# A change to a kernel

A Trainium2 kernel in raw Bass. Each change is traced through the code before it is run; then its result is given, and at the end why.

## The inputs

From the reference program:

~~~python
D_MODEL = 2048
BATCH = 1
SEQ = 256
DEPTH = 1
GRID_W = 64
D_ATTN = D_MODEL // 2
HEAD_DIM = 128
N_ATTN_HEADS = D_ATTN // HEAD_DIM
WIN_R = 8
WIN_C = 16
D_REC = D_MODEL - D_ATTN
REC_BLOCKS = 8
REC_BLOCK_W = D_REC // REC_BLOCKS
CONV_W = 4
C_RG = 8.0
D_IN_PROJ = 3 * D_ATTN + 2 * D_REC
D_FF = -(-8 * D_MODEL // (3 * 256)) * 256
D_PLE = 256
EPS = 1e-6
NEG_INF = -1e9
GLA_HEADS = 4
GLA_DK = 64
GLA_DV = 128
GLA_GATE_RANK = 16
GLA_TAU = 16.0
GLA_CHUNK = 64
DIL_HEADS = 12
DIL_PATTERNS = ((128, 1), (512, 4), (2048, 16))
ROPE_THETA = 500000.0
ROPE_DIM = HEAD_DIM // 4
MASK_VALUE = -1e30
PEER_HEADS = 8
PEER_NKEYS = 128
PEER_NEXPERTS = PEER_NKEYS * PEER_NKEYS
PEER_QDIM = 256
PEER_TOPK = 16
PEER_TOKEN_BLOCK = 128
GLA_QK_W = GLA_HEADS * GLA_DK
GLA_V_W = GLA_HEADS * GLA_DV
DIL_W = DIL_HEADS * HEAD_DIM
MIX_W = GLA_V_W + DIL_W
IN_SPLITS = (GLA_QK_W, GLA_QK_W, GLA_V_W, GLA_GATE_RANK, GLA_GATE_RANK, GLA_V_W, DIL_W, DIL_W, DIL_W)
IN_W = sum(IN_SPLITS)
def setup_inputs(seed=0):
    out = dict(first_inputs(seed))
    for name, value in second_inputs(seed + 1).items():
        if name != "x":
            out[name + "_2"] = value
    return out
def setup_inputs(seed=0):
    import zlib
    import numpy as np
    out = dict(_drawn_inputs(seed))
    spreads = {}
    factors = {'rpb': 4.123,
     'b_rg_a': 8.0,
     'b_rg_i': 8.0,
     'g_attn_out': 3.862,
     'g_rec_out': 3.746,
     'g_mix_post': 2.938,
     'g_ffn_pre': 3.043,
     'g_ffn_post': 3.99,
     'g_ple_pre': 7.586,
     'g_ple_post': 4.067,
     'norm1_g_2': 5.567,
     'gla_up_f_2': 3.262,
     'gla_bias_f_2': 6.991,
     'gla_up_b_2': 3.577,
     'gla_bias_b_2': 7.076,
     'gla_out_g_2': 25.692,
     'q_norm_g_2': 8.0,
     'k_norm_g_2': 8.0,
     'norm2_g_2': 33.68}
    for name, (base, spread) in spreads.items():
        noise = np.random.default_rng([zlib.crc32(name.encode()), seed]).standard_normal(out[name].shape)
        drawn = base * np.exp(spread * noise) if base else spread * noise
        out[name] = jnp.asarray(drawn.astype(out[name].dtype))
    for name, factor in factors.items():
        out[name] = (out[name] * factor).astype(out[name].dtype)
    return out
~~~

## The kernel

This version passes the check below. Parts that the changes do not touch are left out, as marked.

~~~python
import numpy as np
import concourse.bass as bass
from concourse import mybir
from contextlib import ExitStack
F32 = mybir.dt.float32
F32R = mybir.dt.float32r
U32 = mybir.dt.uint32
BF16 = mybir.dt.bfloat16
ALU = mybir.AluOpType
ACT = mybir.ActivationFunctionType
AX = mybir.AxisListType
P = 128
T = 256
TT = T // P
D = 2048
# ... lines 16 to 19 left out
NCH = 512
# ... lines 21 to 30 left out
ROUND0, _n = {}, 0
for _name, _pieces in STAGES:
    ROUND0[_name] = _n // 4
# ... lines 34 to 36 left out
def after(name, pieces):
    return 4 * ROUND0[name] + pieces
# ... lines 39 to 50 left out
NCONS = _n
def shape_constants():
# ... lines 53 to 60 left out
    half = 16
# ... lines 62 to 67 left out
    key, query = lane[:, None], lane[None, :]
# ... lines 69 to 79 left out
def build(nc, stream, cols, cons, band, dil, x, rpb, w_gates, gains, p_t, w_gd, up_fb,
          qk_gain, qk_cols, sub_keys, spill, out):
    ctx = ExitStack()
    with ctx:
        def sem(name):
            return ctx.enter_context(nc.semaphore(name))
# ... lines 86 to 89 left out
        cons_sb = place("cons_sb", [P, NCONS], 0)
# ... lines 91 to 104 left out
        W_AT = RING_AT + 40960
# ... lines 106 to 114 left out
        def con(name, *dims):
            o, w = CONS[name]
            return cons_sb[:, o:o + w]
        def col(name, i, n=1):
# ... lines 119 to 124 stand in the diff
        loaded = [sem(f"loaded{k}") for k in range(4)]
        hi_done, unit_used, half_used = sem("hi_done"), sem("unit_used"), sem("half_used")
        lo_done = [sem(f"lo_done{k}") for k in range(4)]
        free_d, free_a = sem("free_d"), sem("free_a")
        x_hi, x_lo = sem("x_hi"), sem("x_lo")
        dch, ach = sem("dve_chain"), sem("act_chain")
# ... lines 131 to 136 stand in the diff
        rx_done, dg_done, rr_done, rbc_done = (sem(n) for n in (
            "rx_done", "diagonal_done", "rows_done", "rbc_done"))
        gate_raw = sem("gate_raw")
        spilled, got_h = sem("spilled"), sem("got_h")
        h_new, ss_done, ms_done, rms_done, xn_done, tr_done = (sem(n) for n in (
            "h_new", "ss_done", "ms_done", "rms_done", "xn_done", "tr_done"))
        conv_done, gates_done, tanh_done, decay_done, z_done, sqrt_done = (
            sem(n) for n in ("conv_done", "gates_done", "tanh_done", "decay_done", "z_done",
                             "sqrt_done"))
        soft_e, soft_c = sem("soft_e"), sem("soft_c")
        at_s, at_b, at_m, at_e, at_p, at_t, at_c, at_o, at_f = (sem(n) for n in (
            "scores_done", "bias_added", "max_done", "exp_done", "probs_ready", "probs_turned",
            "probs_copied", "heads_done", "heads_copied"))
        mo_sq, mo_sum, mo_ms, mo_rt, mo_ready = (sem(n) for n in (
            "mo_sq", "mo_sum", "mo_ms", "mo_rt", "mo_ready"))
        scan_done, mo_made = sem("scan_done"), sem("mo_made")
        act_post, prod_done = sem("act_post"), sem("prod_done")
        p_hi, p_lo = sem("p_hi"), sem("p_lo")
        sig_done, ple_free, pz_squared = sem("sig_done"), sem("ple_free"), sem("pz_squared")
        hid_hi = sem("hid_hi")
        first_done, h_half = sem("first_done"), sem("h_half")
        last_tt, h_tt = sem("last_tt"), sem("h_tt")
        bank_done = sem("bank_done")
        gate_summed, up_summed, down_summed = (sem(n) for n in (
            "gate_summed", "up_summed", "down_summed"))
        out_stored = sem("out_stored")
        g_pe, g_dve, g_act = sem("gla_pe"), sem("gla_dve"), sem("gla_act")
        qk_reduced, qk_ms, qk_rt, qk_ready, q_turned, k_turned, q_copied, k_copied = (
            sem(n) for n in ("qk_reduced", "qk_ms", "qk_rt", "qk_ready",
                             "q_turned", "k_turned", "q_copied", "k_copied"))
        got_dil, got_keys = sem("got_dil"), sem("got_keys")
        lists_read = sem("lists_read")
        key_scores, route_m, route_e, route_ready, route_turned, routed = (
            sem(n) for n in ("key_scores", "route_m", "route_e", "route_ready", "route_turned",
                             "routed"))
        hot_done, gmat_done = sem("hot_done"), sem("gmat_done")
        act_gated = sem("act_gated")
        gate_split = sem("gate_split")
        gated_done, hh_done, hl_done = sem("gated_done"), sem("hh_done"), sem("hl_done")
        fin_done = sem("fin_done")
# ... lines 177 to 204 left out
        gbc = place("gbc", [P, D], W_AT + 32768)
# ... lines 206 to 213 left out
        EMB, PLE = (0, 2), (1, 3)
# ... lines 215 to 227 left out
        WARM = 312
# ... lines 229 to 323 left out
        def inc_at(d, c, half):
            nth = 1 if (d, c) in ((0, 2), (1, 1)) else 0
            return ps[:, 4 + c % 2 + 2 * nth, half * T:(half + 1) * T]
# ... lines 327 to 332 left out
            return tr_slot(4 * QK_HALF[which][h // 4] + h % 4)
# ... lines 334 to 343 stand in the diff
                    sp.dma_start(raw[:, k, :], stream[bass.ds(i * 4 + k, 1)].rearrange(
                        "a p n -> p (a n)")).then_inc(loaded[k], 16)
            for n, b in enumerate((0, 1, 2, 3, 4, 6, 5, 7)):
                sp.wait_ge(fin_done, n + 1)
                tt, c = out_part(b)
                sp.dma_start(out[tt * P:(tt + 1) * P, c * NCH:(c + 1) * NCH],
                             hx_end[:, tt, c * NCH:(c + 1) * NCH]).then_inc(out_stored, 16)
# ... lines 351 to 368 left out
        def _(act):
            chain = Chain(act, ach)
            act.dma_start(cons_sb[:, 0:P], cons[:, 0:P]).then_inc(got_ident, 16)
# ... lines 372 to 375 left out
            def take_hi(i, k, first=False):
# ... lines 377 to 379 left out
                if not first:
                    act.wait_ge(unit_used, i * 4 + (k - 3))
# ... lines 382 to 386 left out
            def x_split(n, gain, *kbs):
                for kb in kbs:
                    act.wait_ge(tr_done, 16 * n + kb + 1)
                    nc.scalar.activation(xh[:, kb, :], tr_slot(kb % 8), ACT.Copy,
                                         scale=col(gain, kb)).then_inc(x_hi, 1)
# ... lines 392 to 402 left out
            def x_root(n):
                act.wait_ge(ms_done, n + 1)
                if n < 4:
                    nc.scalar.activation(st(RT, 2), st(MS, 2), ACT.Sqrt).then_inc(rms_done, 1)
# ... lines 407 to 412 left out
            def norm(n, gain, following):
# ... lines 414 to 418 left out
                else:
                    take_hi(0, 0, True)
                    act.dma_start(cons_sb[:, P:], cons[:, P:]).then_inc(got_const, 16)
# ... lines 422 to 466 left out
            def root(z):
# ... lines 468 to 470 left out
                nc.scalar.activation(t_ps, (t_z0, t_z1)[z][:], ACT.Sqrt).then_inc(sqrt_done, 1)
# ... lines 472 to 505 left out
            def mo_root(branch):
                act.wait_ge(mo_ms, branch + 1)
                nc.scalar.activation(mo_r[:, branch, :], mo_r[:, branch, :], ACT.Sqrt)\
                    .then_inc(mo_rt, 1)
            def mo_split(branch, r0=None):
                src, to, kb0 = ((xc, xrec[:, :, 0, :], 8), (attn_t, xh, 0))[branch]
                for n in range(8):
                    act.wait_ge(mo_ready, 2 + n // 2 if branch else 1)
                    nc.scalar.activation(to[:, n, :], src[:, n, :], ACT.Copy,
                                         scale=col("g_mo", kb0 + n)).then_inc(x_hi, 1)
# ... lines 516 to 554 left out
            take_ahead(r0 + 1, 2, 3)
            mo_root(1)
# ... lines 557 to 563 stand in the diff
                def squares(where):
                    pair = where % 2
                    if where >= 2:
                        act.wait_ge(free_a, a0 + where - 1)
                    for tt in range(TT):
                        if where == 3 and tt == 0:
                            act.wait_ge(last_tt, 1 + (name == "down"))
                        elif where == 3 or tt == 0:
                            act.wait_ge(unit_used, after(name, ends[where]))
# ... lines 573 to 576 left out
                return squares
            squares = post_squares("out1")
# ... lines 579 to 584 stand in the diff
            squares(3)
            def post_root(n, squared, value):
                act.wait_ge(act_post, 2 * n + 1)
                act.wait_ge(squared, value)
                for tt in range(TT):
                    ins = nc.scalar.activation(st(RT + tt), st(SSP + 4 * tt + 3), ACT.Sqrt,
# ... lines 591 to 615 left out
            act.dma_start(gbc[:], gains[1]).then_inc(got_gain, 16)
# ... lines 617 to 619 left out
            for c in range(4):
# ... lines 621 to 624 left out
                if c == 3:
                    act.wait_ge(unit_used, after("down", 66 + 3))
# ... lines 627 to 633 left out
            take_ahead(ROUND0["gate"], 0, 1)
            squares(3)
            post_root(1, free_a, 60)
# ... lines 637 to 648 stand in the diff
                for tt in range(TT):
                    act.wait_ge(ple_free, 2 * c + tt + 1)
# ... lines 651 to 658 left out
            for c in range(4):
# ... lines 660 to 663 left out
                for u in range(9 * c + 4, 9 * c + 9):
                    take_hi(r0 + u // 4, u % 4)
                    if u == 8:
                        act.wait_ge(h_new, 8)
                        act.dma_start(gbc[:], gains[2]).then_inc(got_gain, 16)
# ... lines 669 to 672 left out
                if c == 2:
                    act.wait_ge(got_in2, 64)
# ... lines 675 to 680 stand in the diff
            def log_sigmoid_parts():
                act.wait_ge(g_pe, 2)
# ... lines 683 to 699 left out
            def silu_r():
                act.wait_ge(unit_used, after("in2", 24))
# ... lines 702 to 706 left out
            def qk_squares(c):
                act.wait_ge(unit_used, after("in2", 32 + 8 * c))
# ... lines 709 to 722 left out
            def o_root():
                act.wait_ge(g_dve, 10)
                nc.scalar.activation(st(GRT, 8), st(GRT, 8), ACT.Sqrt).then_inc(g_act, 1)
# ... lines 726 to 730 left out
            def gla_hi():
                for kb in range(4):
                    act.wait_ge(g_pe, 8 + kb)
                    nc.scalar.activation(xg[:, kb, 0, :], tr_slot(kb), ACT.Copy,
                                         scale=col("g_gla", kb)).then_inc(x_hi, 1)
# ... lines 736 to 835 left out
            act.wait_ge(unit_used, after("peer_down", 255))
# ... lines 837 to 854 left out
        def _(dve):
# ... lines 856 to 890 left out
            def first_block(name, b):
                if b < 3:
                    dve.wait_ge(first_done, 3 * ("in1", "ffn", "in2", "query").index(name) + b + 1)
                else:
                    dve.wait_ge(unit_used, after(name, 8))
            def block_sum(b, to):
                if b < 4:
                    first_block("in1", b)
                else:
                    dve.wait_ge(unit_used, after("in1", 2 * b + 2))
# ... lines 901 to 903 left out
            for n in range(8):
                block_sum(n, xr(n)[:, 2:258]).then_inc(free_d, 1)
                dve.wait_ge(free_d, n + 1)
# ... lines 907 to 961 left out
            def v_copy(c):
                dve.wait_ge(unit_used, after("in1", 40 + 8 * c))
# ... lines 964 to 966 left out
                ins.then_inc(free_d, 1)
            def qk_copy(m):
# ... lines 969 to 972 left out
                ins.then_inc(free_d, 1)
# ... lines 974 to 1011 left out
            def attend(n0, heads, slots, bias_of, times):
# ... lines 1013 to 1034 left out
                def second(h):
                    n = n0 + h
                    dve.wait_ge(at_e, n + 1)
                    sm, si = SM + 2 * (h % 4), SI + 2 * (h % 4)
                    if times is not None:
                        for qt in range(TT):
                            chain.inc(V.scalar_tensor_tensor(
                                out=p_sb_[:, h % 2, qt], in0=p_sb_[:, h % 2, qt], scalar=1.0,
                                in1=times[:, qt], op0=ALU.mult, op1=ALU.mult,
                                accum_out=st(sm + qt)))
                        chain.wait()
                    link(V.reciprocal(st(si, 2), st(sm, 2)))
                    for qt in range(TT):
                        ins = V.tensor_scalar(p_sb_[:, h % 2, qt], p_sb_[:, h % 2, qt],
                                              st(si + qt), None, ALU.mult)
                        if qt == 0:
                            chain.inc(ins)
# ... lines 1052 to 1059 stand in the diff
                if h:
                    link(ins)
                    ins = V.tensor_tensor(sq_sum[:], sq_sum[:], sq_one[:], ALU.add)
                if h < HEADS1 - 1:
                    link(ins)
                else:
                    ins.then_inc(mo_sq, 1)
            def mo_mean(branch):
# ... lines 1068 to 1078 stand in the diff
                    [P, n.stop - n.start, T]), ALU.mult).then_inc(mo_ready, 1)
            def mo_lo(branch, blocks):
                src, to, kb0 = ((xc, xrec, 8), (attn_t, xx, 0))[branch]
                for n in blocks:
                    dve.wait_ge(mo_ready, 2 + n // 2 if branch else 1)
                    dve.wait_ge(x_hi, 16 + 8 * branch + n + 1)
                    V.scalar_tensor_tensor(out=to[:, n, 1, :], in0=src[:, n, :],
                                           scalar=col("g_mo", kb0 + n),
                                           in1=to[:, n, 0, :].bitcast(F32), op0=ALU.mult,
                                           op1=ALU.subtract).then_inc(x_lo, 1)
            first, second = attend(0, HEADS1, at1, lambda h: bias[:, h], None)
# ... lines 1090 to 1101 left out
            second(1)
            qk_copy(5)
            banded(2)
            for h in range(2, HEADS1):
                if h < HEADS1 - 1:
                    qk_copy(2 * h + 2)
                if h == 2:
# ... lines 1109 to 1129 stand in the diff
            mo_times(1, slice(6, 8))
            mo_lo(1, range(4, 8))
# ... lines 1132 to 1140 left out
            def post_chunk(c):
                for tt in range(TT):
                    ins = V.tensor_tensor(y[:, tt, c * NCH:(c + 1) * NCH],
                                          ps[:, 2 * (c % 2) + tt, :],
                                          gbc[:, c * NCH:(c + 1) * NCH], ALU.mult)
                    if tt == 0:
# ... lines 1147 to 1154 stand in the diff
                        dve.wait_ge(p_hi, 1)
                        V.tensor_tensor(p_l[:], p_sb[:], p_h[:].bitcast(F32), ALU.subtract)\
# ... lines 1157 to 1159 left out
            def post(n, frees, gain, rows, last_chunk=False):
                dve.wait_ge(free_d, frees - last_chunk)
                dve.wait_ge(act_post, 2 * n + 2)
                link(V.reciprocal(st(RI, 2), st(RT, 2)))
                def h_chunk(c):
                    for tt in range(TT):
                        v = hx[:, tt, c * NCH:(c + 1) * NCH]
                        ins = V.scalar_tensor_tensor(
                            out=v, in0=y[:, tt, c * NCH:(c + 1) * NCH], scalar=st(RI + tt), in1=v,
# ... lines 1169 to 1171 left out
                        elif tt == 0:
                            chain.inc(ins)
# ... lines 1174 to 1179 stand in the diff
                else:
                    h_chunk(1)
# ... lines 1182 to 1184 left out
                if last_chunk:
                    chain.wait()
                    dve.wait_ge(free_d, frees)
# ... lines 1188 to 1195 left out
            def hidden(f, s, first=False):
                if first:
                    first_block("ffn", 2 * f)
                else:
                    dve.wait_ge(unit_used, f * 4 + after("ffn", 2))
# ... lines 1201 to 1207 left out
                else:
                    dve.wait_ge(unit_used, f * 4 + after("ffn", 4))
# ... lines 1210 to 1220 left out
                V.tensor_tensor(hid_l[:, bass.ds(f, 1), :].rearrange("p a t -> p (a t)")
# ... lines 1222 to 1224 left out
                                ALU.subtract).then_inc(free_d, 1)
                dve.wait_ge(free_d, f + 31)
            hidden(0, 0, True)
            hidden(1, 1, True)
            with dve.Fori(1, FB // 2) as i:
                for s in range(2):
# ... lines 1231 to 1237 stand in the diff
                    chain.wait()
                for tt in range(TT):
# ... lines 1240 to 1243 left out
                for tt in range(TT):
                    chain.inc(V.tensor_tensor(y[:, tt, c * NCH:(c + 1) * NCH], pz[:, tt, :],
                                              gbc[:, c * NCH:(c + 1) * NCH], ALU.mult))
# ... lines 1247 to 1253 left out
            for b in range(4):
                first_block("in2", b)
                V.tensor_reduce((qa_t, ka_t)[b // 2][:, b % 2, :], both_sums(b), AX.X, ALU.add)\
                    .then_inc(free_d, 1)
            dve.wait_ge(free_d, 82)
# ... lines 1259 to 1284 left out
            def n_copy(n, to):
                dve.wait_ge(unit_used, after("in2", 16 + 8 * n))
# ... lines 1287 to 1289 left out
                ins.then_inc(free_d, 1)
# ... lines 1291 to 1311 left out
            def qk_normalise(c):
# ... lines 1313 to 1331 left out
                ins.then_inc(free_d, 1)
                chain.wait()
                dve.wait_ge(free_d, 84 + c)
# ... lines 1335 to 1429 left out
            for kb in range(4):
                dve.wait_ge(x_hi, 80 + kb + 1)
# ... lines 1432 to 1441 left out
            first, second = attend(HEADS1, HEADS2, at2, lambda h: dil_sb[:, 0], dil_sb[:, 1])
            first(0)
            for h in range(HEADS2):
                second(h)
# ... lines 1446 to 1449 left out
                if h == 2:
                    n_copy(9, lambda tt: vn[:, tt, NCH:2 * NCH])
                if h == 6:
# ... lines 1453 to 1460 stand in the diff
                        ins.then_inc(*((h_half, 1) if c == 3 else (dch, 1)))
# ... lines 1462 to 1486 left out
            for b in range(KB):
                if b < 4:
                    first_block("query", b)
                else:
                    dve.wait_ge(unit_used, after("query", 2 * b + 2))
                V.tensor_reduce(qry_t[:, b, :], both_sums(b % 4), AX.X, ALU.add)\
                    .then_inc(free_d, 1)
            def early_sums(*js):
                for j in js:
                    dve.wait_ge(unit_used, after("peer_down", 2 * j + 2))
# ... lines 1497 to 1613 left out
            def block_sums(j):
                dve.wait_ge(unit_used, after("peer_down", 2 * j + 2))
# ... lines 1616 to 1668 left out
            dve.wait_ge(unit_used, after("peer_up", 128))
# ... lines 1670 to 1678 left out
        def _(pe):
            M = nc.tensor
            def exact(out_ap, a, b, n, start, stop):
                M.matmul(out_ap, a[0], b[0], start=start, stop=False)
                M.matmul(out_ap, a[0], b[1], start=False, stop=False)
                return M.matmul(out_ap, a[1], b[0], start=False, stop=stop)
            def ready(i, k, half):
                pe.wait_ge(lo_done[k], i * 2 + (half + 1))
            def rounded(i, k):
                pe.wait_ge(hi_done, i * 4 + (k + 1))
            def wide(i_, b_, w_h, first):
                M.matmul(ps[:, b_, :], w_h, xx[:, i_].rearrange("p a t -> p (a t)"), start=first,
# ... lines 1691 to 1708 stand in the diff
                turn(n, range(4) if q == 0 else range(2 * q + 2, min(2 * q + 4, KB)))
                if q == 0 and meanwhile:
                    meanwhile()
                pe.wait_ge(x_lo, 16 * BUILD[n] + 2 * q + 2)
            def first_blocks(i, n, rows, freed=0):
                for q in range(7):
                    turn_for(n, q, lambda: keep_busy(2 if n else 5, t_bank(0), cons_sb if n else idle))
                    if q == 0 and freed:
                        pe.wait_ge(free_d, freed)
                    rounded(i + q // 4, q % 4)
                    for j in range(2):
# ... lines 1720 to 1728 stand in the diff
                for j in range(2):
                    ready(i + 1, 3, j)
                if rows is not None:
                    pe.wait_ge(got_const, 16)
                    pe.wait_ge(dg_done, rows + 1)
                    for tt in range(TT):
                        ins = plain(ps[:, 4, tt * P:(tt + 1) * P], ones, dg[:, tt, :], True, True)
                    ins.then_inc(rr_done, 1)
                for b in range(4):
# ... lines 1738 to 1744 stand in the diff
                        elif b == 3:
                            ins.then_inc((half_used, unit_used)[j], 1)
            def n_piece(i, k, pair, kb0, first, last, a=None, in_turn=None):
                ah, al = a or (xh, xl)
                rounded(i, k)
                for j in range(2):
                    f = slice(j * NCH, (j + 1) * NCH)
                    def of_rounded(tt):
                        t = slice(tt * P, (tt + 1) * P)
                        M.matmul(ps[:, 2 * pair + tt, :], ah[:, kb0 + j, t], hi[:, k, f],
                                 start=first and j == 0, stop=False)
                        M.matmul(ps[:, 2 * pair + tt, :], al[:, kb0 + j, t], hi[:, k, f],
                                 start=False, stop=False)
                    def of_rest(tt):
                        t = slice(tt * P, (tt + 1) * P)
                        return M.matmul(ps[:, 2 * pair + tt, :], ah[:, kb0 + j, t],
                                        lo[:, k % 2, f], start=False, stop=last and j == 1)
                    if in_turn and j == 1:
                        ready(i, k, j)
                        of_rounded(0)
                        of_rest(0).then_inc(in_turn, 1)
                        of_rounded(1)
                    else:
                        of_rounded(0)
                        of_rounded(1)
                        ready(i, k, j)
                        of_rest(0)
                    of_rest(1).then_inc((half_used, unit_used)[j], 1)
# ... lines 1773 to 1779 left out
            def turn(n, kbs):
# ... lines 1781 to 1789 left out
                for kb in kbs:
                    if kb % 4 == 0:
                        pe.wait_ge(*((got_x[kb // 4], 16) if n == 0 else
# ... lines 1793 to 1795 left out
                    if kb >= 4:
                        pe.wait_ge(x_lo, 16 * BUILD[n] + kb - 3)
# ... lines 1798 to 1821 left out
            for b in range(4, 16):
                if b >= 12:
# ... lines 1824 to 1830 stand in the diff
                pe.wait_ge(yg_summed, 6 + 2 * c)
                n_chunk(8 + 2 * c, c)
            def sums(branch):
                pe.wait_ge(mo_sq, branch + 1)
                squares = [sq_sum[:]] if branch else [th_i[:, 1, n, :] for n in range(8)]
                for n, sq in enumerate(squares):
                    ins = plain(ps[:, SUM_BANK[branch], 0:T], ones, sq, n == 0,
# ... lines 1838 to 1868 left out
            scores, turned, heads_out = attend(
                0, HEADS1, at1, lambda h: q_t[:, h, :], lambda h: k_t[:, h, :],
# ... lines 1871 to 1877 stand in the diff
                if m == 4:
                    pe.wait_ge(free_d, 14)
# ... lines 1880 to 1883 left out
                if m == 6:
                    heads_out(0)
                    turned(1)
                    pe.wait_ge(free_d, 16)
# ... lines 1888 to 1891 left out
                if m >= 8 and m % 2 == 0:
                    pe.wait_ge(free_d, 10 + m)
# ... lines 1894 to 1897 left out
            def out1_piece(s, q, c):
                if q >= 4:
                    a, kb0 = (xrec[:, :, 0, :], xrec[:, :, 1, :]), 2 * q - 8
                else:
                    a, kb0 = None, 2 * q
                n_piece(ROUND0["out1"] + s // 4, s % 4, c % 2, kb0, s in (0, 1, 16, 24),
                        s + 1 in OUT1_ENDS, a, last_tt if s == 31 else None)
            pe.wait_ge(free_d, 24)
            pe.wait_ge(x_lo, 24)
            out1_piece(0, *OUT1[0])
            pe.wait_ge(free_d, 26)
# ... lines 1909 to 1925 left out
            for c in range(2, 4):
                pe.wait_ge(free_d, 26 + c - 1)
# ... lines 1928 to 1930 left out
            r0 = ROUND0["ffn"]
# ... lines 1932 to 1938 stand in the diff
            pe.wait_ge(free_d, 29)
# ... lines 1940 to 1943 left out
            r0 = ROUND0["down"]
            def down_chunk(i, c, early=False):
                for q in range(22):
                    if early and q in (0, 21):
                        pe.wait_ge(free_d, 72 if q == 0 else 74)
# ... lines 1949 to 1955 left out
            for c in range(2):
                pe.wait_ge(free_d, 75 + c)
# ... lines 1958 to 1960 left out
            for c in range(4):
                u = 9 * c
                if c == 0:
                    pe.wait_ge(free_d, 77)
# ... lines 1965 to 1975 left out
                for q in range(8):
                    u = 9 * c + 1 + q
                    if c == 0:
                        def meanwhile():
# ... lines 1980 to 1986 stand in the diff
            pe.wait_ge(sig_done, 8)
# ... lines 1988 to 1990 left out
            for kb in range(KB):
                ins = exact(ps[0:32, 4, 0:T], [m[:, kb, :] for m in (wgd_h, wgd_l)],
                            [m[:, kb, :] for m in (xh, xl)], T, kb == 0, kb == KB - 1)
# ... lines 1994 to 2026 left out
            def gla_out():
                pe.wait_ge(g_dve, 8)
                for tt in range(TT):
                    for h in range(4):
                        bank, at_ = 4 + 2 * tt + h % 2, (h // 2) * P
# ... lines 2032 to 2037 left out
                        for c in (2 * tt, 2 * tt + 1):
                            for d in range(2):
# ... lines 2040 to 2042 left out
                                half = slice(64 * (c % 2), 64 * (c % 2) + 64)
# ... lines 2044 to 2058 left out
            def turn_gla():
                pe.wait_ge(g_dve, 11)
                for kb in range(4):
                    pe.wait_ge(q_copied, 4 + kb + 1)
# ... lines 2063 to 2070 left out
            for n in range(9):
                for s_, v_ in zip((free_d, free_a), waits[n]):
# ... lines 2073 to 2087 left out
            for q in range(8):
                if q in turns:
                    turns[q]()
                n_piece(r0 + 18 + q // 4, q % 4, 0, 2 * q, q == 0, q == 7)
            def out2_inputs(q):
                if q < 2:
                    return (xg[:, :, 0, :], xg[:, :, 1, :]), 2 * q
# ... lines 2095 to 2101 stand in the diff
                if s < 16:
                    if s == 0:
                        pe.wait_ge(free_d, 89)
                        pe.wait_ge(free_a, 67)
                    if s == 8:
                        pe.wait_ge(free_d, 90)
                    q = s % 8
                    n_piece(i, k, (s // 8 + 1) % 2, 2 * q, q == 0, q == 7)
                else:
                    q, c = att_out(s)
                    if q == 0:
                        pe.wait_ge(free_d, 91 + c)
# ... lines 2114 to 2132 left out
            r0 = ROUND0["out2"]
# ... lines 2134 to 2137 left out
            keep_busy(6, t_bank(4))
            pe.wait_ge(h_new, 16)
# ... lines 2140 to 2163 stand in the diff
            scores_of_keys(1)
            with pe.Fori(3, 10) as i:
                down_blocks(i)
            pe.wait_ge(route_ready, 1)
            for k in range(3):
                for tt in range(TT):
                    ins = M.transpose(ps[:, 4 + k, tt * P:(tt + 1) * P],
# ... lines 2171 to 2177 stand in the diff
                if not isinstance(m, int) or m >= 2:
                    pe.wait_ge(gated_done, m - 1)
                for n in range(HOTS):
                    for part in range(3):
                        ins = plain(ps[:, 4 + j % 2, n * P:(n + 1) * P], hot_i[:, n, :],
                                    hot_j[:, n, part, :], part == 0, part == 2)
# ... lines 2184 to 2194 stand in the diff
                    ready(i + r0, k, n)
                    if first and half == 0:
                        pe.wait_ge(down_summed, 127 + n)
                    for tt in range(TT):
                        ins = exact(ps[:, 4 * half + 2 * tt + n, :],
                                    [m[:, k, tt * P:(tt + 1) * P] for m in (hg_h, hg_l)],
                                    [m[:, q, n * NCH:(n + 1) * NCH]
                                     for m, q in ((hi, k), (lo, k % 2))], NCH, first, last)
                        if last and half == 1:
                            ins.then_inc(bank_done, 1)
                        elif tt == 1:
                            ins.then_inc((half_used, unit_used)[n], 1)
# ... lines 2207 to 2236 left out
def lay_out(x, p, g_mix_pre, w_in, rpb, conv_w, conv_b, w_rg_a, b_rg_a, w_rg_i, b_rg_i, lam,
# ... lines 2238 to 2280 left out
    gains = np.stack([np.broadcast_to(g[0], (P, D)) for g in (g_mix_post, g_ffn_post, g_ple_post)])
# ... lines 2282 to 2316 left out
~~~

## The check

Each version is built for the chip and then run in the instruction-level simulator with its race detector on. The run must end, and the outputs must be finite and agree with the reference within bounds. A version can fail by a data race, a semaphore race, a deadlock, NaN or inf, wrong values, a read of memory that it has not written, or a refusal by the build. The simulator fills memory that was never written with NaN and refuses most reads of bytes that still belong to an earlier tile.

## Change 1, to the kernel above

~~~diff
--- before.py
+++ after.py
@@ -119,6 +119,7 @@
             o, _ = COLS[name]
             return cols_sb[:, o + i:o + i + n]
         ident, ones, iota = con("ident"), con("ones"), con("iota")
+        ident_2 = cons_sb[:, 0:P // 2].bitcast(BF16)
         def st(i, n=1):
             return small[:, i:i + n]
         ps = ctx.enter_context(nc.psum_tensor("ps", [P, 8, 512], F32))
@@ -131,6 +132,7 @@
         got_ident, got_cols, got_const, got_wg, got_bias, got_gain = (sem(n) for n in (
             "got_ident", "got_cols", "got_const", "got_gate_weights", "got_bias", "got_gain"))
         idle_set = sem("idle_set")
+        got_first_gain = [sem(f"got_first_gain{c}") for c in range(4)]
         got_ple, got_in2 = sem("got_ple"), sem("got_in2")
         yg_summed, yg_ready = sem("yg_summed"), sem("yg_ready")
         got_x = [sem(f"got_x{c}") for c in range(4)]
@@ -334,10 +336,19 @@
         @block.sync
         def _(sp):
             x_in = x.rearrange("(a p) n -> p a n", a=TT)
-            for c in range(4):
+            def x_part(c):
                 f = slice(c * NCH, (c + 1) * NCH)
                 sp.dma_start(hx[:, :, f], x_in[:, :, f]).then_inc(got_x[c], 16)
+            def first_piece(c):
                 sp.dma_start(raw[:, c, :], stream[c]).then_inc(loaded[c], 16)
+            x_part(0)
+            first_piece(0)
+            first_piece(1)
+            x_part(1)
+            first_piece(2)
+            first_piece(3)
+            x_part(2)
+            x_part(3)
             with sp.Fori(1, ROUNDS) as i:
                 for k in range(4):
                     sp.wait_ge(lo_done[k], i * 2)
@@ -557,7 +568,10 @@
             take_ahead(r0 + 2, 0)
             mo_split(1, r0 + 2)
             act.wait_ge(x_lo, 32)
-            act.dma_start(gbc[:], gains[0]).then_inc(got_gain, 16)
+            def first_gain(c):
+                f = slice(c * NCH, (c + 1) * NCH)
+                act.dma_start(gbc[:, f], gains[0, :, f]).then_inc(got_first_gain[c], 16)
+            first_gain(0)
             def post_squares(name):
                 ends = OUT1_ENDS if name == "out1" else [22 * (c + 1) for c in range(4)]
                 a0 = {"out1": 8, "down": 56}[name]
@@ -579,6 +593,8 @@
             r0 = ROUND0["out1"]
             for u in range(32):
                 take_hi(r0 + u // 4, u % 4)
+                if u in (14, 18, 22):
+                    first_gain((14, 18, 22).index(u) + 1)
                 if u in (17, 19, 27):
                     squares((17, 19, 27).index(u))
             take_ahead(ROUND0["ffn"], 0, 1)
@@ -637,12 +653,15 @@
             norm(2, "g_ple", "gate")
             r0 = ROUND0["gate"]
             def sigmoids(c):
-                act.wait_ge(unit_used, after("gate", 9 * c + 9))
+                if c < 3:
+                    act.wait_ge(unit_used, after("gate", 9 * c + 9))
                 if c >= 2:
                     act.wait_ge(ple_free, 2 * c - 2)
                     act.wait_ge(pz_squared, c - 1)
                 act.wait_ge(rx_done, 3)
                 for tt in range(TT):
+                    if c == 3:
+                        act.wait_ge(*((unit_used, after("gate", 36)) if tt else (last_tt, 3)))
                     nc.scalar.activation(sig[:, c % 2, tt, :], ps[:, 2 * PLE[c % 2] + tt, :],
                                          ACT.Sigmoid, scale=st(RX + tt)).then_inc(sig_done, 1)
             def gated_squares(c):
@@ -675,6 +694,7 @@
                     nc.scalar.activation(wgd_h[:], wgd[:], ACT.Copy).then_inc(g_act, 1)
             take_ahead(ROUND0["in2"], 0, 1)
             sigmoids(3)
+            nc.scalar.activation(st(WARM), ones[:, 0:1], ACT.Sqrt)
             gated_squares(3)
             post_root(2, pz_squared, 4)
             norm(3, "g_n1", "in2")
@@ -1052,8 +1072,12 @@
                     ins.then_inc(at_p, 1)
                 return first, second
             def head_out(h):
+                head_copy(h)
+                head_squares(h)
+            def head_copy(h):
                 dve.wait_ge(at_o, h + 1)
                 V.tensor_copy(attn_t[:, h, :], ps[:, 7, 0:T]).then_inc(at_f, 1)
+            def head_squares(h):
                 dve.wait_ge(at_f, h + 1)
                 to = sq_sum if h == 0 else sq_one
                 ins = V.tensor_tensor(to[:], attn_t[:, h, :], attn_t[:, h, :], ALU.mult)
@@ -1068,11 +1092,9 @@
                 dve.wait_ge(mo_sum, branch + 1)
                 V.tensor_scalar(mo_r[:, branch, :], ps[:, SUM_BANK[branch], 0:T], 1.0 / 1024, EPS,
                                 ALU.mult, ALU.add).then_inc(mo_ms, 1)
-            def mo_scale(branch):
+            def mo_inverse(branch):
                 dve.wait_ge(mo_rt, branch + 1)
                 link(V.reciprocal(mo_r[:, branch, :], mo_r[:, branch, :]))
-                for n in ((slice(0, 8),), (slice(0, 2), slice(2, 4)))[branch]:
-                    mo_times(branch, n)
             def mo_times(branch, n):
                 m = (xc, attn_t)[branch][:, n]
                 V.tensor_tensor(m, m, mo_r[:, branch, :].unsqueeze(1).to_broadcast(
@@ -1109,21 +1131,26 @@
                     head_out(0)
                 chain.wait()
                 first(h)
+                if h > 2:
+                    head_copy(h - 1)
+                second(h)
                 if h == 2:
-                    second(h)
-                head_out(h - 1)
-                if h > 2:
-                    second(h)
+                    head_copy(h - 1)
+                head_squares(h - 1)
                 if h < HEADS1 - 1:
                     qk_copy(2 * h + 3)
                     banded(h + 1)
                 if h == 2:
-                    mo_scale(0)
+                    mo_inverse(0)
+                if h == 3:
+                    mo_times(0, slice(0, 8))
                 if 4 <= h < 6:
                     mo_lo(0, range(4 * h - 16, 4 * h - 12))
             head_out(HEADS1 - 1)
             mo_mean(1)
-            mo_scale(1)
+            mo_inverse(1)
+            for n in (slice(0, 2), slice(2, 4)):
+                mo_times(1, n)
             mo_lo(1, (0, 1))
             mo_times(1, slice(4, 6))
             mo_lo(1, (2, 3))
@@ -1147,8 +1174,8 @@
                         chain.inc(ins)
                 ins.then_inc(free_d, 1)
             def post_chunks(name, n):
-                dve.wait_ge(got_gain, 16 * (n + 1))
                 for c in range(3):
+                    dve.wait_ge(got_gain if n else got_first_gain[c], 16)
                     dve.wait_ge(free_a, {"out1": 8, "down": 56}[name] + c + 1)
                     post_chunk(c)
                     if name == "down" and c == 2:
@@ -1174,6 +1201,8 @@
                     ins.then_inc(h_new, 1)
                 h_chunk(0)
                 if last_chunk:
+                    if n == 0:
+                        dve.wait_ge(got_first_gain[3], 16)
                     post_chunk(3)
                     x_rest(n + 1, gain, 0, 1, 2, 3)
                     h_chunk(1)
@@ -1231,7 +1260,7 @@
                     hidden(i * 2 + s, s)
             post_chunks("down", 1)
             post(1, 78, "g_ple", None, True)
-            dve.wait_ge(got_gain, 48)
+            dve.wait_ge(got_gain, 32)
             for c in range(4):
                 if c:
                     dve.wait_ge(pz_squared, c)
@@ -1453,8 +1482,11 @@
                     n_copy(10, lambda tt: vn[:, tt, 2 * NCH:3 * NCH])
             head_out2(HEADS2 - 1)
             for c in range(4):
-                dve.wait_ge(unit_used, after("out2", (15, 16, 24, 32)[c]))
                 for tt in range(TT):
+                    if c == 3 and tt == 0:
+                        dve.wait_ge(last_tt, 4)
+                    elif c == 3 or tt == 0:
+                        dve.wait_ge(unit_used, after("out2", (15, 16, 24, 32)[c]))
                     v = hx[:, tt, c * NCH:(c + 1) * NCH]
                     ins = V.tensor_tensor(v, ps[:, 2 * ((c + 1) % 2) + tt, :], v, ALU.add)
                     if tt == 0:
@@ -1691,18 +1723,18 @@
                          stop=False)
             def rest(i_, b_, w_l, last):
                 return M.matmul(t_bank(b_), w_l, xh[:, i_, :], start=False, stop=last)
-            def t_block(i, k0, bank):
+            def t_block(i, k0, bank, short=False):
+                if short:
+                    M.matmul(ps[:, bank, 0:P], ident_2, ident_2, start=True, stop=True)
                 for half in range(2):
                     k = k0 + half
                     rounded(i, k)
                     for four in range(2):
-                        js = range(4 * four, 4 * four + 4)
-                        for j in js:
+                        for j in range(4 * four, 4 * four + 4):
                             kb = 8 * half + j
                             wide(kb, bank, hi[:, k, j * P:(j + 1) * P], kb == 0)
-                        ready(i, k, four)
-                        for j in js:
-                            kb = 8 * half + j
+                            if j % 4 == 0:
+                                ready(i, k, four)
                             ins = rest(kb, bank, lo[:, k % 2, j * P:(j + 1) * P], kb == KB - 1)
                         ins.then_inc((half_used, unit_used)[four], 1)
             def turn_for(n, q, meanwhile=None):
@@ -1720,9 +1752,8 @@
                         for b in range(4):
                             f = slice(j * NCH + b * P, j * NCH + (b + 1) * P)
                             wide(2 * q + j, b, hi[:, q % 4, f], (q, j) == (0, 0))
-                        ready(i + q // 4, q % 4, j)
-                        for b in range(4):
-                            f = slice(j * NCH + b * P, j * NCH + (b + 1) * P)
+                            if b == 0:
+                                ready(i + q // 4, q % 4, j)
                             ins = rest(2 * q + j, b, lo[:, q % 2, f], False)
                         ins.then_inc((half_used, unit_used)[j], 1)
                 turn_for(n, 7)
@@ -1738,7 +1769,6 @@
                     fs = [slice(j * NCH + b * P, j * NCH + (b + 1) * P) for j in range(2)]
                     for j in range(2):
                         wide(14 + j, b, hi[:, 3, fs[j]], False)
-                    for j in range(2):
                         ins = rest(14 + j, b, lo[:, 1, fs[j]], j == 1)
                         if b < 3 and j == 1:
                             ins.then_inc(first_done, 1)
@@ -1824,7 +1854,7 @@
                     pe.wait_ge(yg_summed, b - 11)
                 else:
                     pe.wait_ge(free_d, b - 3)
-                t_block(b // 2, 2 * (b % 2), b % 4)
+                t_block(b // 2, 2 * (b % 2), b % 4, b % 4 == 0)
                 if b in (8, 10, 12, 14):
                     gates((b - 8) // 2)
             for c in range(2):
@@ -1871,7 +1901,7 @@
                 lambda h, kt: v_n[:, kt, h * P:(h + 1) * P], lambda h: pe.wait_ge(at_f, h))
             for m in range(16):
                 pe.wait_ge(free_d, 9 + m // 2 if m < 4 else 10 + m - 3)
-                t_block(12 + m // 2, 2 * (m % 2), m % 4)
+                t_block(12 + m // 2, 2 * (m % 2), m % 4, m % 4 == 0)
                 if m == 3:
                     pe.wait_ge(free_d, 12)
                     scores(0)
@@ -1932,7 +1962,7 @@
             def ffn_blocks(i):
                 for s in range(2):
                     pe.wait_ge(gate_raw, i * 2 + (s - 1))
-                    t_block(i * 2 + (r0 + s), 0, 2 * s)
+                    t_block(i * 2 + (r0 + s), 0, 2 * s, s == 0)
                     pe.wait_ge(up_summed, i * 2 + (s - 1))
                     t_block(i * 2 + (r0 + s), 2, 2 * s + 1)
             pe.wait_ge(free_a, 11)
@@ -1980,7 +2010,8 @@
                             pe.wait_ge(free_d, 78)
                             keep_busy(2, t_bank(2))
                         turn_for(2, q, meanwhile)
-                    n_piece(r0 + u // 4, u % 4, PLE[c % 2], 2 * q, q == 0, q == 7)
+                    n_piece(r0 + u // 4, u % 4, PLE[c % 2], 2 * q, q == 0, q == 7,
+                            in_turn=last_tt if (c, q) == (3, 7) else None)
             r0 = ROUND0["in2"]
             pe.wait_ge(ple_free, 6)
             keep_busy(10, t_bank(0))
@@ -2095,7 +2126,8 @@
                 return (xq[:, :, 0, :], xq[:, :, 1, :]), 2 * q - 4
             def out2_piece(i, k, c, q):
                 a, kb0 = out2_inputs(q)
-                n_piece(i, k, (c + 1) % 2, kb0, q == 0, q == 7, a)
+                n_piece(i, k, (c + 1) % 2, kb0, q == 0, q == 7, a,
+                        last_tt if (c, q) == (3, 7) else None)
             def att_piece(s):
                 u = ATT0 + s
                 i, k = ROUND0["in2"] + u // 4, u % 4
@@ -2140,24 +2172,26 @@
             first_blocks(ROUND0["query"], 4, None)
             for b in range(4, KB):
                 pe.wait_ge(free_d, 92 + b - 3)
-                t_block(ROUND0["query"] + b // 2, 2 * (b % 2), b % 4)
+                t_block(ROUND0["query"] + b // 2, 2 * (b % 2), b % 4, b % 4 == 0)
             def scores_of_keys(tt):
                 for r in range(16):
+                    if (tt, r) == (0, 15):
+                        pe.wait_ge(free_d, 108)
                     ins = plain(ps[:, 4 + r // 4, (r % 4) * P:(r % 4 + 1) * P],
                                 qry_t[:, r, tt * P:(tt + 1) * P], keys_t[:, r, :], True, True)
                 ins.then_inc(key_scores, 1)
-            pe.wait_ge(free_d, 108)
+            pe.wait_ge(free_d, 107)
             pe.wait_ge(got_keys, 32)
             scores_of_keys(0)
             r0 = ROUND0["peer_down"]
-            def down_blocks(i, after_block=None):
+            def down_blocks(i, after_block=None, short=True):
                 for j in range(4):
                     pe.wait_ge(down_summed, i * 4 + (j - 3))
-                    t_block(i * 2 + (r0 + j // 2), 2 * (j % 2), j)
+                    t_block(i * 2 + (r0 + j // 2), 2 * (j % 2), j, short and j == 0)
                     if after_block:
                         after_block(i, j)
             for j in range(4):
-                t_block(r0 + j // 2, 2 * (j % 2), j)
+                t_block(r0 + j // 2, 2 * (j % 2), j, j == 0)
             with pe.Fori(1, 3) as i:
                 down_blocks(i)
             pe.wait_ge(lists_read, 16)
@@ -2171,7 +2205,7 @@
                                       route[:, k, tt * P:(tt + 1) * P], ident)
             ins.then_inc(route_turned, 1)
             with pe.Fori(10, GATE0 // 4) as i:
-                down_blocks(i)
+                down_blocks(i, None, False)
             def gates_of(i, j):
                 m = i * 4 + (j - GATE0)
                 pe.wait_ge(hot_done, m + 1)
@@ -2184,11 +2218,11 @@
                 ins.then_inc(gmat_done, 1)
             pe.wait_ge(routed, 1)
             g0 = GATE0 // 4
-            down_blocks(g0, gates_of)
+            down_blocks(g0, gates_of, False)
             with pe.Fori(g0 + 1, g0 + GROUPS // 4) as i:
-                down_blocks(i, gates_of)
+                down_blocks(i, gates_of, False)
             with pe.Fori(g0 + GROUPS // 4, 32) as i:
-                down_blocks(i)
+                down_blocks(i, None, False)
             def up_piece(i, k, half, first=False, last=False):
                 pe.wait_ge(hl_done, i * 4 + (k + 1))
                 for n in range(2):
~~~

### Trace

1. Hunks in order.
- `ident_2`: BF16 view of `cons_sb[:, 0:64]`.
- Four semaphores `got_first_gain`.
- SP: first `hx` and `raw` loads reordered.
- ACT: the `gbc` gain 0 load becomes four 512-column loads.
- ACT `sigmoids(3)`: tt 0 waits `last_tt` 3. A Sqrt into `st(WARM)` is added.
- DVE: `head_out` and `mo_scale` are split, and the head loop is reordered.
- DVE: gain waits in `post_chunks`, `post` and the ple stage.
- DVE out2: `last_tt` 4 for c=3.
- PE: `t_block` and `first_blocks` interleave `wide` and `rest`, with an optional short matmul.
- PE: `in_turn` on gate and out2.
- PE: `free_d` 108 moves into the key scores.

2. `ident_2`. 64 fp32 columns are 256 bytes, so 128 bf16 columns: a [128,128] stationary and moving operand, output `ps[:, bank, 0:128]` in fp32, one bank. The halves of 1.0 are 0x0000 and 0x3F80, both finite. Both operands are bf16 and TensorE writes PSUM. Columns 0:P arrive under `got_ident`, and PE has transposed with `ident` in the norm before any `t_block`. The operand is legal and written.

3. Does the short matmul disturb an open sum? It runs at the head of `t_block`, before `wide(kb=0)` with start=True. The Trainium skill's PSUM page says a first matmul clears the bank's bits and overwrites, so the identity data in columns 0:128 is replaced. Its bank must be free at that point rather than after `rounded`:
- in1 b=4 follows `free_d` 1.
- b=12 follows `yg_summed` 1.
- m=0 follows `free_d` 9.
- ffn s=0 follows `gate_raw` 2i-1.
- query b=4 follows `free_d` 93.
- peer_down j=0 in the loops follows `down_summed` 4i-3.

The unlooped peer_down j=0 has no wait of its own; step 4 takes it.

4. Query sums: b=4 waits 92+1=93 for block 0's bank, so block b's sum brings `free_d` to 93+b. Block 12 (bank 0) gives 105, block 14 gives 107, block 15 gives 108. The new wait 107 covers `qry_t` rows 0..14, and `(tt, r) == (0, 15)` waits 108 before row 15. Bank 0 is free at 105, below 107. Bank 3, used by j=3, is free because 108 was passed in `scores_of_keys(0)`. Score banks 4..7 are as before.

5. Interleave in `t_block`. For four=0: wide(0), ready, rest(0), wide(1), rest(1), and so on. `ready` precedes the first `lo` read of each four. Start comes only on wide(0) and stop on rest(15). The increment still follows the last rest of the four, so `lo` and `hi` are released no earlier than their reads; matmuls complete in program order. In `first_blocks`, `f` is set before both calls for each b and `ready` falls at b=0. In the last piece both `ready` waits stand before the loops. At b=3, j=0, `half_used` fires after the last read of lo half 0; wide(15) reads only `hi`, which `take_hi` reuses on `unit_used`. Can a consumer of `half_used` overwrite `hi`? In `t_block` it already fires while hi's second half is unread, and it concerns the `lo` half. No fault.

6. SP order: each x part has its own `got_x[c]`, each piece its own `loaded[c]`, with the same destinations. The loop starts at round 1 as before. Four more semaphores bring roughly 114 to 118, below the 256 on the core, of which some are reserved.

7. Gains. Load c writes 512 columns and adds 16 to its own semaphore. DVE c=0..2 waits `got_first_gain[c]` when n=0, and chunk 3 waits `got_first_gain[3]` in `post` before `post_chunk(3)`. `got_gain` now rises 16 (gains[1]) and 32 (gains[2]); the waits are 16 for down and 32 for ple. The first load keeps its `x_lo` 32 guard and the rest come later on ACT. Can ACT starve DVE? Loads 1, 2, 3 are issued at u=14, 18, 22, while squares(0), (1), (2) are at 17, 19, 27. squares(2) needs `free_a` 9, then DVE may run chunks without ACT being blocked. `gains[0, :, f]` is [128,512] and matches. Clean.

8. `last_tt`: out1 gives 1, down 2, gate (3,7) 3, out2 (3,7) 4, all from PE in order. Gate c=3 uses PLE[1]=3, banks 6 and 7. In the last half, `of_rest(0)` ends bank 6 and increments, then bank 7 is written while ACT reads bank 6; the banks differ. tt=1 waits `unit_used` 36. The embedding piece u=27 is earlier on PE, so readers after `sig_done` are covered. Out2 c=3 has pair 0: DVE reads bank 0 at `last_tt` 4 and PE finishes bank 1; tt=1 waits 32. The left-out out2 loop is not seen, but (3,7) is the closing piece because stop is q==7.

9. The Sqrt warm-up reads `ones`, loaded under `got_const`. PE waited on that for its row sums, and ACT's later root depends on PE. `st(WARM)` is an existing column whose printed lines show no reader. The value goes nowhere.

10. Head loop, h=2: first(2), second(2), copy(1), squares(1): the old order. h=3: first(3), copy(2), second(3), squares(2). copy(2) waits `at_o` 3, which needs second(2), already done; PE's heads for 3 wait on `at_f` 3, given by copy(2) as before. Only the squares move, and their sole consumer is `mo_sq` 2, raised in `head_out(7)`. `sq_one` is rewritten after a `link` of the previous add. Does second(3) need the chain wait that the squares used to give? Its reciprocal goes through `link`, its inputs follow `at_e`, and first(2), second(2) were already adjacent.

11. `mo_times(0)` moves from the end of h=2 to the end of h=3, after second(3), which waits `at_e` 4. ACT's `mo_split(0)` waits `mo_ready` 1. Suspicion: if ACT splits between exp(2) and exp(3), DVE waits on exp(3) and ACT on `mo_ready`, a deadlock. The ACT head loop is left out, so its position is not shown. What is shown: `mo_lo(0, range(0, 4))` waits `x_hi` 17..20 only at the end of h=4, after second(4). ACT may therefore split after exp(3) or exp(4) without stalling either, and the new mo_times at h=3 is ready for both positions. A split placed ahead of exp(3), such as right after `mo_root(0)`, would lock. This stays open. Data order is sound: `mo_inverse(0)` ends with `link`, and mo_r branch 0 is untouched until h=3. Counts of `mo_ready` stay 1, then 2..5.

12. Branch 1: `mo_inverse(1)`, then times for 0:2 and 2:4, identical to the removed loop.

13. Weighing: no printed line gives a race, a wrong count or an illegal operand. The one open risk is a deadlock between `mo_split(0)` and `second(3)`, resting on left-out ACT lines; the late `mo_lo` speaks mildly against it. The riskiest new access is the short matmul's write into bank 0 before peer_down, closed by `pe.wait_ge(free_d, 107)`. The forecast is a pass, with deadlock as the main alternative.

Verdict before the run: it passes the check (chance of passing: 77 in 100).

### Result

The version passed the check. It also gave the right result on a Trainium2 chip.

## Why change 1 passed

A near version failed with a semaphore race:

~~~text
SemaphoreRace: Activation (I-799) increments semaphore 122:got_gain from 16 to 32 and is not ordered after DVE (I-3915)'s wait for it >= 16, which can be met by Activation (I-786) (incremented it to 16) and also by this update: on hardware the wait may pass after either.
~~~

From that version to this one:

~~~diff
--- before.py
+++ after.py
@@ -133,4 +133,5 @@
             "got_ident", "got_cols", "got_const", "got_gate_weights", "got_bias", "got_gain"))
         idle_set = sem("idle_set")
+        got_first_gain = [sem(f"got_first_gain{c}") for c in range(4)]
         got_ple, got_in2 = sem("got_ple"), sem("got_in2")
         yg_summed, yg_ready = sem("yg_summed"), sem("yg_ready")
@@ -570,5 +571,5 @@
             def first_gain(c):
                 f = slice(c * NCH, (c + 1) * NCH)
-                act.dma_start(gbc[:, f], gains[0, :, f]).then_inc(got_gain, 16)
+                act.dma_start(gbc[:, f], gains[0, :, f]).then_inc(got_first_gain[c], 16)
             first_gain(0)
             def post_squares(name):
@@ -1175,5 +1176,5 @@
             def post_chunks(name, n):
                 for c in range(3):
-                    dve.wait_ge(got_gain, 16 * (5 if n else c + 1))
+                    dve.wait_ge(got_gain if n else got_first_gain[c], 16)
                     dve.wait_ge(free_a, {"out1": 8, "down": 56}[name] + c + 1)
                     post_chunk(c)
@@ -1202,5 +1203,5 @@
                 if last_chunk:
                     if n == 0:
-                        dve.wait_ge(got_gain, 64)
+                        dve.wait_ge(got_first_gain[3], 16)
                     post_chunk(3)
                     x_rest(n + 1, gain, 0, 1, 2, 3)
@@ -1260,5 +1261,5 @@
             post_chunks("down", 1)
             post(1, 78, "g_ple", None, True)
-            dve.wait_ge(got_gain, 96)
+            dve.wait_ge(got_gain, 32)
             for c in range(4):
                 if c:
@@ -2205,5 +2206,5 @@
             ins.then_inc(route_turned, 1)
             with pe.Fori(10, GATE0 // 4) as i:
-                down_blocks(i)
+                down_blocks(i, None, False)
             def gates_of(i, j):
                 m = i * 4 + (j - GATE0)
~~~

The easiest break is the split of the gain 0 load. `first_gain(c)` issues four DMAs, the last three at u = 14, 18 and 22, and nothing printed holds the load at u = 14 back until DVE has passed its wait for the first slice, or until the first load has landed. DVE must know that one particular 512-column slice of `gbc` has landed.

The near version counted all four on `got_gain`. Its message shows the failure: ACT I-799 raises the semaphore from 16 to 32 unordered after DVE I-3915's wait for 16, and nothing orders it after I-786's increments either, so either load's increments could help meet that wait. I-3915 is likely the c = 0 wait of `post_chunks("out1", 0)`. The DMA page states the same rule: two DMAs in flight on one semaphore can pass a wait for the first before the first has fully landed.

Here `.then_inc(got_first_gain[c], 16)` gives each slice its own semaphore. DVE waits `got_first_gain[c]` for chunks 0 to 2 and `got_first_gain[3]` before `post_chunk(3)`. Each receives one increment of 16.

`got_gain` keeps two loads, reaching 16 and then 32. The `gains[2]` load stands behind `act.wait_ge(h_new, 8)`. DVE likely brings `h_new` to 8 only in the second `post`, after its waits for 16 in `post_chunks("down", 1)`; part of that code is left out.

The trace in hindsight. The forecast was right. Step 7 decided it on the real risk: it recorded that each load "adds 16 to its own semaphore" and matched every wait. It did not say that sharing one semaphore would race, and it did not ask what orders the `gains[2]` increment to 32 after DVE's wait for 16, or after the `gains[1]` increments that this wait counts; the printed `act.wait_ge(h_new, 8)` bears on that.



Step 11 rested on left-out ACT lines and leaned on the late `mo_lo`; the clean run settles its doubt, since no deadlock between `mo_split(0)` and `second(3)` occurred. Step 8's unseen out2 loop and step 9's unseen readers of `st(WARM)` rested on a guess too, and the pass bears them out.

To carry over. When one DMA is split into several that can be in flight together, check that a wait for a particular piece uses a semaphore only that piece increments, and that any later load on a shared semaphore is issued only after the earlier wait has passed, or after the increments that this wait counts have arrived.
